# A change to a kernel

A Trainium2 kernel in raw Bass. Each change is traced through the code before it is run; then its result is given, and at the end why.

## The inputs

From the reference program:

~~~python
D_MODEL = 1024
BATCH = 1
SEQ = 1024
DEPTH = 2
DEC_BATCH = 1
DEC_SEQ = 256
PAST_LEN = 128
N_MIXERS = 2
N_CONV_LAYERS = (DEPTH + 1) // 2
N_ATTN_LAYERS = DEPTH // 2
CONV_WIDTH = 31
N_HEADS = 16
HEAD_DIM = D_MODEL // N_HEADS
N_KV_HEADS = 4
GROUP = N_HEADS // N_KV_HEADS
WINDOW = 128
BLOCK = 128
D_FF = 2752
FFN_CONV_WIDTH = 3
LN_EPS = 1e-5
NEG_BIG = -1e30
DEEPNORM_ALPHA = (2.0 * DEPTH) ** 0.25
DEEPNORM_BETA = (8.0 * DEPTH) ** -0.25
kernel_name = "hybrid_conformer_swa_convffn_encoder"
_drawn_inputs = setup_inputs
def setup_inputs(seed: int = 0) -> dict:
    key = jax.random.key(seed)
    ks = jax.random.split(key, 32)
    D, F, KVD = D_MODEL, D_FF, N_KV_HEADS * HEAD_DIM
    nA, nB = N_CONV_LAYERS, N_ATTN_LAYERS
    def nrm(k, shape, scale):
        return jax.random.normal(k, shape, jnp.float32) * scale
    def gain(k, shape):
        return 1.0 + nrm(k, shape, 0.02)
    beta = DEEPNORM_BETA
    w_k = nrm(ks[10], (nB, D, KVD), D ** -0.5)
    w_v = nrm(ks[11], (nB, D, KVD), D ** -0.5 * beta)
    return {
        "x_prompt": nrm(ks[0], (BATCH, SEQ, D), 1.0),
        "x_sample": nrm(ks[1], (DEC_BATCH, DEC_SEQ, D), 1.0),
        "conv_w_pw1": nrm(ks[2], (nA, D, 2 * D), D ** -0.5),
        "conv_b_pw1": nrm(ks[3], (nA, 2 * D), 0.02),
        "conv_w_dw": nrm(ks[4], (nA, CONV_WIDTH, D), CONV_WIDTH ** -0.5),
        "conv_b_dw": nrm(ks[5], (nA, D), 0.02),
        "conv_norm_g": gain(ks[6], (nA, D)),
        "conv_norm_b": nrm(ks[7], (nA, D), 0.02),
        "conv_w_pw2": nrm(ks[8], (nA, D, D), D ** -0.5 * beta),
        "conv_b_pw2": nrm(ks[9], (nA, D), 0.02),
        "attn_w_q": nrm(ks[12], (nB, D, N_HEADS * HEAD_DIM), D ** -0.5),
        "attn_w_kv": jnp.concatenate([w_k, w_v], axis=-1),
        "attn_w_o": nrm(ks[13], (nB, N_HEADS * HEAD_DIM, D), D ** -0.5 * beta),
        "attn_sink": nrm(ks[14], (nB, N_HEADS), 0.5),
        "ffn_w_up": nrm(ks[15], (DEPTH, D, 2 * F), D ** -0.5),
        "ffn_w_dw": nrm(ks[16], (DEPTH, FFN_CONV_WIDTH, 2 * F), FFN_CONV_WIDTH ** -0.5),
        "ffn_b_dw": nrm(ks[17], (DEPTH, 2 * F), 0.02),
        "ffn_w_down": nrm(ks[18], (DEPTH, F, D), F ** -0.5 * beta),
        "ln_mix_g": gain(ks[19], (DEPTH, D)),
        "ln_mix_b": nrm(ks[20], (DEPTH, D), 0.02),
        "ln_ffn_g": gain(ks[21], (DEPTH, D)),
        "ln_ffn_b": nrm(ks[22], (DEPTH, D), 0.02),
    }
def setup_inputs(seed=0):
    import zlib
    import numpy as np
    out = dict(_drawn_inputs(seed))
    spreads = {}
    factors = {'conv_b_pw1': 8.0,
     'conv_b_dw': 6.591,
     'conv_norm_g': 22.647,
     'conv_norm_b': 24.206,
     'conv_b_pw2': 21.607,
     'attn_sink': 8.0,
     'ffn_b_dw': 6.666}
    for name, (base, spread) in spreads.items():
        noise = np.random.default_rng([zlib.crc32(name.encode()), seed]).standard_normal(out[name].shape)
        drawn = base * np.exp(spread * noise) if base else spread * noise
        out[name] = __import__('jax').numpy.asarray(drawn.astype(out[name].dtype))
    for name, factor in factors.items():
        out[name] = (out[name] * factor).astype(out[name].dtype)
    return out
~~~

## The kernel

This version passes the check below. Parts that the changes do not touch are left out, as marked.

~~~python
from contextlib import ExitStack
import concourse.bass as bass
from concourse import mybir
F32 = mybir.dt.float32
F32R = mybir.dt.float32r
I32 = mybir.dt.int32
ALU = mybir.AluOpType
ACT = mybir.ActivationFunctionType
AX_X = mybir.AxisListType.X
P = 128
HALF = 512
RAW = 4
RING = 8
class Count:
# ... lines 15 to 18 left out
    def one(self):
        self.n += 1
        return 1
    def now(self):
        return self.loop + self.n
    def rounds(self, engine, count, body, per_round):
        body(0, True)
        before = self.n
# ... lines 27 to 29 left out
        assert self.n == before + per_round, (self.n - before, per_round)
        self.n, self.loop = before + (count - 1) * per_round, 0
def trunk(nc, w, out_prompt, out_sample, residual_dram):
    D = w["x_prompt"].shape[2]
    S0, S1 = w["x_prompt"].shape[1], w["x_sample"].shape[1]
    T = S0 + S1
    TT = T // P
    KT = D // P
    T0 = S0 // P
    TAPS = w["conv_w_dw"].shape[1]
    PAD = TAPS // 2
    NKV = 4
    NH = w["attn_sink"].shape[1]
    GROUP = NH // NKV
    HD = D // NH
    KVD = NKV * HD
    F = w["ffn_w_down"].shape[1]
    FT = F // P
# ... lines 48 to 54 stand in the diff
    FAR = 1.0e35
    CHUNKS = [(0, HALF), (HALF, HALF), (S0, S1)]
    assert S0 == 2 * HALF and S1 <= HALF and FR == 64 and D == 2 * HALF and HD == 64
    GROUPS = (FT - 1) // 2
    assert 2 * GROUPS + 1 == FT and GROUPS % 2 == 0
    CONV_COLS = 2 * FT + 1
    UNIT = 2
    B_PW1 = 0
# ... lines 63 to 74 left out
    assert len(DOWN_AT) == GROUPS + 1
# ... lines 76 to 81 left out
    with ExitStack() as ctx:
        def sb(name, shape, dt=F32, where=ctx):
            return where.enter_context(nc.sbuf_tensor(name, shape, dt))
        def sem(name):
            return ctx.enter_context(nc.semaphore(name))
# ... lines 87 to 95 left out
        raw = sb("raw_pieces", [P, RAW, HALF])
        WH = sb("w_hi", [P, RING, HALF], F32R)
        WL = sb("w_lo", [P, RING, HALF], F32R)
        ident = sb("ident", [P, P])
        ffn_tab = sb("ffn_conv_table", [P, DEPTH, 4, CONV_COLS])
        chan = sb("channel_table", [P, 5, KT])
        stats = sb("stats", [P, 2, 2, 6])
        mv = sb("mean_var", [P, TT, 2])
        std = sb("std", [P, TT])
        rstd = sb("rstd", [P, TT])
# ... lines 106 to 109 left out
        with ExitStack() as a:
            WIDE = PAD + S0 + PAD + S1 + PAD
            glu = sb("glu", [P, 2, WIDE], where=a)
            glu_hi = sb("glu_hi", [P, WIDE], F32R, where=a)
            glu_lo = sb("glu_lo", [P, WIDE], F32R, where=a)
            acc = sb("conv_acc", [P, 2, S0 + PAD + S1], where=a)
            diag = sb("tap_diagonals", [P, 2, PE_TAPS, P], F32R, where=a)
            conv_tab = sb("conv_table", [P, KT, TAPS], where=a)
# ... lines 118 to 120 left out
            last_lo = sb("last_tap_lo", [P, MORE_TAPS + PE_TAPS], where=a)
        with ExitStack() as a:
            normed = sb("conv_normed", [P, TT, D], where=a)
# ... lines 124 to 128 left out
        OUT_AT = [0, HALF - 1, S0, T]
        OUT_MAX = HALF + 1
        with ExitStack() as a:
            h_first = [sb("h_hi_third", [P, HW], F32R, where=a), sb("h_lo_third", [P, HW], F32R, where=a)]
            HR = sb("h_rest", [P, HW], F32R, where=a)
            h_slot = [[sb(f"h_{part}_{i}", [P, HW], F32R, where=a) for part in ("hi", "lo")] for i in range(2)]
# ... lines 135 to 137 left out
        HH, HL = ([h_slot[0][i], h_slot[1][i], h_first[i]] for i in range(2))
# ... lines 139 to 155 left out
        conv = y[:].rearrange("p t d -> p (t d)").rearrange("p (k t) -> p k t", k=KT)
        act_out = y[:, TT - 2:TT, :].rearrange("p b (k t) -> p b k t", t=P)
        q_sb = conv
        bank = [ctx.enter_context(nc.psum_tensor(f"bank{i}", [P, HALF], F32)) for i in range(8)]
# ... lines 160 to 170 left out
        vec_step = sem("vec_step")
        act_passed = sem("act_passed")
        turned = sem("tile_turned")
        turned_hi = sem("turned_hi")
        turned_lo = sem("turned_lo")
        pw1_done = sem("pw1_done")
        sig_ready = sem("sig_ready")
        glu_done = sem("glu_done")
        glu_hi_ready = sem("glu_hi_ready")
        glu_lo_ready = sem("glu_lo_ready")
        diag_ready = sem("diagonals_ready")
# ... lines 182 to 187 stand in the diff
        cn_turned = sem("conv_normed_turned")
        silu_ready = sem("silu_ready")
        silu_hi = sem("silu_hi")
        silu_lo = sem("silu_lo")
        std_ready = sem("std_ready")
        conv_var = sem("conv_variances_ready")
        conv_std = sem("conv_deviations_ready")
        var_ready = sem("var_ready")
# ... lines 196 to 238 left out
        def cols(t):
            return slice(t * P, (t + 1) * P)
        def tap_columns(ch, side):
            n = CHUNKS[ch][1]
            if ch == 1:
                return [(slice(2, n + 1), slice(0, n - 1))] if side < 0 else [(slice(0, n), slice(0, n))]
            m = OUT_AT[ch + 1] - OUT_AT[ch]
            return [(slice(1, m), slice(0, m - 1))] if side < 0 else [(slice(0, n - 1), slice(1, n))]
# ... lines 247 to 256 left out
        def _(sp):
# ... lines 258 to 304 left out
            for n in range(2):
                for k in range(KT):
                    row_piece(B_PW2 + n * KT + k, w["conv_w_pw2"][0, cols(k), n * HALF:(n + 1) * HALF])
            def ffn_pieces(layer):
                up, down, base = w["ffn_w_up"][layer], w["ffn_w_down"][layer], FFN_BASE[layer]
                def down_pieces(g):
                    for j in range(4):
                        row_piece(base + DOWN_AT[g] + j, down[cols(2 * g + j % 2), (j // 2) * HALF:(j // 2 + 1) * HALF])
# ... lines 313 to 318 left out
                for half in range(2):
                    paired_piece(base + UP_AT[FT] + half, rest, half)
                down_pieces(GROUPS - 1)
                for n in range(2):
                    p = base + DOWN_AT[GROUPS] + 2 * n
                    row_piece(p, down[cols(FT - 1), n * HALF:(n + 1) * HALF])
                    slot_free(p + 1)
                    for s in range(2):
                        sp.dma_start(raw[s * FR:(s + 1) * FR, (p + 1) % RAW, :],
                                     down[FT * P:F, n * HALF:(n + 1) * HALF]).then_inc(raw_landed[(p + 1) % RAW], 16)
# ... lines 329 to 334 left out
            for c in range(KT):
                for half in range(2):
                    paired_piece(B_Q + 2 * c + half, q_cols[:, :, c // GROUP, :, c % GROUP, :], half)
            o_rows = w["attn_w_o"][0].rearrange("(rr s r d) n -> rr s r d n", rr=2, s=2, r=GROUP)
            for n in range(2):
                for k in range(KT):
                    p = B_O + n * KT + k
                    slot_free(p)
                    for s in range(2):
                        sp.dma_start(raw[s * HD:(s + 1) * HD, p % RAW, :],
                                     o_rows[k // GROUP, s, k % GROUP, :, n * HALF:(n + 1) * HALF]
# ... lines 346 to 349 left out
                sp.dma_start(out_rows[t], y[:, t, :]).then_inc(out_stored, 16)
            sp.wait_ge(out_stored, 16 * TT)
        ATT = [(n, rr, par) for n in range(TT) for rr in range(2) for par in range(2)]
        def key_blocks(n):
            lo, hi = (0, T0) if n < T0 else (T0, TT)
            return range(max(lo, n - 1), min(hi, n + 2))
        KEYS_TO = [sum(len(key_blocks(n)) for n, _, _ in ATT[:i]) for i in range(len(ATT) + 1)]
        SCORE_BANKS = (0, 1, 7)
        N_TABLE_DMAS = 8 * DEPTH + 6
        V_TAPS = TAPS - PE_TAPS
        EARLY = 4
# ... lines 361 to 370 stand in the diff
        N_PROJ = 2 * TT
        GAINS_BY = [32, 64, 96, 128]
        GAIN_ROWS = [(gain[:], shift[:]), [rows[:, :, T - P:T] for rows in rows_mid], (gain[:], shift[:]),
                     (gain_end[:], shift_end[:])]
        TURN_BANK = [[4, 6, 4, 6, 4, 6, 4, 6, 4, 4], [0, 6, 0, 6, 0, 6, 4, 6, 4, 6], [0] * TT,
                     [0, 6, 0, 6, 0, 6, 4, 6, 4, 6]]
        GLU_COL = [PAD, PAD + HALF, PAD + S0 + PAD]
        H_CHUNK = [min(ch for ch in range(3) if (t + 1) * P <= OUT_AT[ch + 1]) for t in range(TT)]
# ... lines 379 to 396 left out
        for t in range(TT):
            NORM_ORDER_V += [("add", t), ("stats", t)] + ([("low", t - 1)] if t else []) + [("norm", t)]
# ... lines 399 to 403 left out
        def _(pool):
            step = Count()
            pool.memset(ident[:], 0.0).then_inc(pool_step, step.one())
            pool.wait_ge(pool_step, step.now())
            pool.affine_select(out=ident[:], in_=ident[:], compare_op=ALU.not_equal, fill=1.0, base=0,
                               pattern=[[-1, P]], channel_multiplier=1).then_inc(consts_ready, 1)
            pool.memset(eps[:, 0:1], EPS).then_inc(pool_step, step.one())
# ... lines 411 to 421 left out
            pool.iota(dist_i[:], pattern=[[-1, 3 * P]], base=P, channel_multiplier=1).then_inc(pool_step, step.one())
            pool.wait_ge(pool_step, step.now())
            pool.tensor_copy(dist[:], dist_i[:]).then_inc(pool_step, step.one())
            pool.wait_ge(pool_step, step.now())
            pool.affine_select(out=dist[:], in_=dist[:], compare_op=ALU.is_ge, fill=FAR, base=0,
                               pattern=[[1, 3 * P]], channel_multiplier=-1).then_inc(pool_step, step.one())
            pool.wait_ge(pool_step, step.now())
# ... lines 429 to 445 left out
            def normalise_half(i):
                nk, b = len(key_blocks(ATT[i][0])) * P, i % 3
                pool.wait_ge(recip_ready, i + 1)
                for r in range(GROUP // 2, GROUP):
                    ins = pool.tensor_scalar(probs[:, b, r, 0:nk], probs[:, b, r, 0:nk], srec[:, b, r:r + 1],
                                             None, ALU.mult)
                ins.then_inc(probs_ready_pool, 1)
# ... lines 453 to 467 left out
            for t in range(TT):
                pool.wait_ge(out_normed, t + 1)
                pool.tensor_tensor(y[:, t, :], y[:, t, :], shift_end[:], ALU.add).then_inc(out_ready, 1)
        @block.tensor
        def _(pe):
            owed = [False]
            def product(out, left, right, first, last, uses=0):
                mm = pe.matmul(out, left[0], right[0], start=first, stop=False)
                if owed[0]:
                    mm.then_inc(piece_used, 1)
                pe.matmul(out, left[0], right[1], start=False, stop=False)
                owed[0] = bool(uses)
                return pe.matmul(out, left[1], right[0], start=False, stop=last)
# ... lines 481 to 484 left out
            def wblock(p, k):
                s = (p + k // 4) % RING
                c = slice((k % 4) * P, (k % 4 + 1) * P)
                return WH[:, s, c], WL[:, s, c]
            def xpart(k, c0, n):
                return XH[:, k, c0:c0 + n], XL[:, k, c0:c0 + n]
            def turn_tile(use, t):
# ... lines 492 to 494 left out
                for half in range(2):
                    if before:
                        pe.wait_ge(turned_lo, 2 * (TT * use + before[-1]) + half + 1)
                    for j in range(4):
                        mm = pe.transpose(bank[TURN_BANK[use][t] + half][:, cols(j)],
                                          y[:, t, cols(4 * half + j)], ident[:])
                    mm.then_inc(turned, 1)
# ... lines 502 to 505 left out
            for t in range(TILES_TO[0]):
                turn_x(t)
            def turn_tables():
                pe.wait_ge(consts_ready, 3)
                pe.wait_ge(tables_landed, 16 * N_TABLE_DMAS)
                pe.wait_ge(turned_lo, 2 * TILES_TO[1])
                for layer in range(DEPTH):
                    for tap in range(4):
                        o = (4 * layer + tap) * CONV_COLS
                        mm = pe.transpose(bank[6][:, o:o + CONV_COLS], ffn_rows[:, layer, tap, :],
                                          ident[0:CONV_COLS, 0:CONV_COLS])
                mm.then_inc(tab_turned, 1)
                for k in range(KT):
                    mm = pe.transpose(bank[7][:, k * TAPS:(k + 1) * TAPS], conv_rows[:, cols(k)],
                                      ident[0:TAPS, 0:TAPS])
                mm.then_inc(tab_turned, 1)
                n = 5 * KT
                pe.transpose(bank[7][:, KT * TAPS:KT * TAPS + n], chan_rows[:, :], ident[0:n, 0:n]
                             ).then_inc(tab_turned, 1)
            def back_tile(t):
                pe.wait_ge(cn_ready, t + 1)
                if t >= 2:
                    pe.wait_ge(silu_ready, t - 1)
                for k in range(KT):
                    mm = pe.transpose(bank[4 + 2 * (t % 2) + k // 4][:, cols(k % 4)], normed[:, t, cols(k)],
                                      ident[:])
                mm.then_inc(cn_turned, 1)
            def pair_chunk(p, left, right, c0, n, last_chunk, between={}):
                for b, q in ((left, p), (right, p + UNIT)):
                    for k in range(KT):
                        between.get(KT * (q > p) + k, lambda: None)()
                        mm = product(bank[b][:, 0:n], wblock(q, k), xpart(k, c0, n),
                                     k == 0, k == KT - 1, uses=last_chunk and k % 4 == 3)
                return mm
            def conv_taps(c, i, first, more=0):
                hi, lo = last_glu if more else (glu_hi, glu_lo)
                pe.wait_ge(diag_ready, i * 2 + c + 1)
# ... lines 543 to 554 stand in the diff
                for c in range(2):
                    for ch, (c0, n) in enumerate(CHUNKS):
                        s = 3 * c + ch
                        if first and c == 0:
                            pe.wait_ge(turned_lo, 2 * TILES_TO[ch])
                        if ch == 0:
                            pe.wait_ge(piece_split, i * 8 + 4 * c + 2)
                        if not first or s >= 3:
                            pe.wait_ge(glu_done, i * 6 + s - 2)
                        turns = [range(TILES_TO[0], TILES_TO[1]), range(TILES_TO[1], TT)]
                        between = {}
                        if first and c == 0 and ch < 2:
# ... lines 567 to 571 left out
                        pair_chunk(B_PW1 + 4 * c, 2 * ch, 2 * ch + 1, c0, n, ch == 2, between
                                   ).then_inc(pw1_done, 1)
                    if c == 1:
                        conv_taps(0, i, first)
                    elif not first:
                        conv_taps(1, i - 1, False)
            rounds(KT // 2, pw1_round)
            conv_taps(1, KT // 2 - 1, False, more=MORE_TAPS)
            def turn_conv(t, k):
                return pe.transpose(bank[2 * (t % 2) + k // 4][:, cols(k % 4)], conv[:, k, cols(t)], ident[:])
            pe.wait_ge(conv_done, KT - 1)
# ... lines 583 to 593 stand in the diff
            def projection_bank(use, n, t):
                if n == 0:
                    if t >= 8:
                        pe.wait_ge(proj_kept, N_PROJ * use + t - 7)
                    return bank[t % 8]
                pe.wait_ge(proj_kept, N_PROJ * use + (t + 3 if t < 4 else TT + t - 3))
                return bank[2 + t % 4]
            def project(base, use, n, k, t):
                p = base + n * KT + k
                out = projection_bank(use, n, t) if k == 0 else bank[t % 8 if n == 0 else 2 + t % 4]
                pe.wait_ge(piece_split, p + 1)
                mm = product(out[:, :], xpart(k, t * P, P), (WH[:, p % RING, :], WL[:, p % RING, :]),
                             k == 0, k == KT - 1, uses=(t == TT - 1))
                if k == KT - 1:
                    mm.then_inc(proj_done, 1)
# ... lines 609 to 633 left out
            def ffn(layer, use):
# ... lines 635 to 639 left out
                def up_chunk_ready(f, ch):
# ... lines 641 to 645 left out
                    if f == 0:
                        pe.wait_ge(turned_lo, 2 * (TT * use + TILES_TO[ch]))
# ... lines 648 to 651 left out
                def up_tile(f):
                    for ch, (x0, n) in enumerate(CHUNKS):
# ... lines 654 to 656 left out
                        for part in range(2):
                            p = base + UP_AT[f] + UNIT * part
                            for k in range(KT):
                                between.get(KT * part + k, lambda: None)()
                                mm = product(bank[2 * (s % 2) + part][:, 0:n], wblock(p, k),
                                             (XH[:, k, x0:x0 + n], XL[:, k, x0:x0 + n]),
                                             k == 0, k == KT - 1, uses=(ch == 2 and k % 4 == 3))
                        mm.then_inc(ffn_up, 1)
                def up_rest():
                    p = base + UP_AT[FT]
                    for ch, (x0, n) in enumerate(CHUNKS):
                        s = 3 * FT + ch
                        up_chunk_ready(FT, ch)
                        for k in range(KT):
                            mm = product(bank[2 * (s % 2)][:, 0:n], wblock(p, k),
                                         (XH[:, k, x0:x0 + n], XL[:, k, x0:x0 + n]),
                                         k == 0, k == KT - 1, uses=(ch == 2 and k % 4 == 3))
                        mm.then_inc(ffn_up, 1)
# ... lines 675 to 678 left out
                def down_pair(g):
                    for n in range(2):
                        p = base + DOWN_AT[g] + 2 * n
                        pe.wait_ge(piece_split, p + 2)
                        for t in range(TT):
# ... lines 684 to 686 left out
                            for j in range(2):
                                q, h = (p + j) % RING, (2 * g + j) % 3
                                mm = product(out[:, :], (HH[h][:, cols(t)], HL[h][:, cols(t)]),
                                             (WH[:, q, :], WL[:, q, :]), j == 0, j == 1, uses=(t == TT - 1))
                            mm.then_inc(down_done, 1)
                def last_down(t):
# ... lines 693 to 695 left out
                    for n in range(2):
# ... lines 697 to 701 left out
                        mm = pe.matmul(out[:, :], HR[:, cols(t)], WH[:, q, :], start=False, stop=False)
                        if owed[0]:
                            mm.then_inc(piece_used, 1)
# ... lines 705 to 724 left out
            def channel_projection(p, ch):
                c0, n = CHUNKS[ch]
                out = take_bank()
                pe.wait_ge(piece_split, p + 2)
                for k in range(KT):
                    mm = product(out[:, 0:n], wblock(p, k), xpart(k, c0, n),
                                 k == 0, k == KT - 1, uses=(ch == 2 and k % 4 == 3))
                mm.then_inc(qkv_done, 1)
            def v_projection(t):
                out = take_bank()
                pe.wait_ge(piece_split, B_KV + 4)
                for k in range(KT):
                    q, c = (B_KV + k // 2) % RING, slice((k % 2) * KVD, (k % 2 + 1) * KVD)
                    mm = product(out[:, 0:KVD], xpart(k, t * P, P), (WH[:, q, c], WL[:, q, c]),
                                 k == 0, k == KT - 1, uses=(t == TT - 1 and k % 2 == 1))
                mm.then_inc(qkv_done, 1)
            last_down = ffn(0, 1)
            for what, j in END_ORDER:
# ... lines 743 to 746 left out
                else:
                    pe.wait_ge(turned_lo, 2 * (TT * 2 + (TILES_TO[j[1]] if what == "k" else j + 1)))
# ... lines 749 to 755 left out
            def scores(i):
                n, rr, par = ATT[i]
                kb = key_blocks(n)
                half = slice(par * HD, (par + 1) * HD)
# ... lines 760 to 769 left out
            for i, (n, rr, par) in enumerate(ATT):
# ... lines 771 to 775 left out
                for j in range(len(kb)):
                    for r in range(GROUP):
                        mm = pe.transpose(bank[2 + j][:, cols(r)], probs[:, i % 3, r, cols(j)], ident[:])
                    mm.then_inc(probs_turned, 1)
# ... lines 780 to 795 left out
        def _(act):
# ... lines 797 to 800 left out
            def load_x(first, end):
                for t in range(first, end):
# ... lines 803 to 809 left out
            def deviation(ln, t):
                act.wait_ge(var_ready, TT * ln + t + 1)
                act.activation(std[:, t:t + 1], mv[:, t, 1:2], ACT.Sqrt, bias=eps[:, 1 if ln else 0:][:, 0:1]
# ... lines 813 to 816 left out
            def x_high(use, t):
                for half in range(2):
                    act.wait_ge(turned, 2 * (TT * use + t) + half + 1)
                    act.activation(XH[:, 4 * half:4 * half + 4, cols(t)],
                                   bank[TURN_BANK[use][t] + half][:].rearrange("p (k t) -> p k t", t=P), ACT.Copy
# ... lines 822 to 835 left out
            def diagonals(c, i):
                act.sem_inc(act_passed, 1)
                for part, table in enumerate((tap_hi[:].bitcast(F32), tap_lo[:])):
                    for j in range(PE_TAPS):
                        ins = act.activation(diag[:, part, j, :], ident[:], ACT.Copy,
                                             scale=table[:, bass.ds(i * 2 + c, 1), j])
                ins.then_inc(diag_ready, 1)
            def keep_taps(c, i, first, from_ch=0, to_ch=3):
                for ch, (c0, n) in list(enumerate(CHUNKS))[from_ch:to_ch]:
                    u = 3 * c + ch
                    act.wait_ge(taps_done, i * 6 + u + 1)
                    if ch == 0 and not first:
                        act.wait_ge(conv_done, i * 2 + c - 1)
                    act.sem_inc(act_passed, 1)
# ... lines 850 to 861 stand in the diff
                        s = 3 * c + ch
                        act.wait_ge(pw1_done, i * 6 + s + 1)
                        act.sem_inc(act_passed, 1)
                        act.activation(conv[:, bass.ds(i * 2 + c, 1), c0:c0 + n], bank[2 * ch + 1][:, 0:n],
# ... lines 866 to 878 stand in the diff
                    elif not first:
                        keep_taps(1, i - 1, i == 1)
                    act.wait_ge(glu_done, i * 6 + 3 * c + 3)
                    act.activation(glu_hi[:], glu[:, c, :], ACT.Copy).then_inc(glu_hi_ready, 1)
                    diagonals(c, i)
            pw1_round(0, True)
            pw1_round(1, False)
            with act.Fori(2, KT // 2 - 1) as i:
                pw1_round(i, False)
            pw1_round(KT // 2 - 1, False, last=True)
            for t in range(TT):
                act.wait_ge(ct_turned, t + 1)
                for half in range(2):
                    ins = act.activation(normed[:, t, half * HALF:(half + 1) * HALF],
                                         bank[2 * (t % 2) + half][:], ACT.Copy)
                ins.then_inc(ct_kept, 1)
                if t in (EARLY + 1, TT - 1):
                    t0, t1 = (0, EARLY) if t == EARLY + 1 else (EARLY, TT)
                    act.wait_ge(conv_var, t1)
                    act.activation(std[:, t0:t1], mv[:, t0:t1, 1], ACT.Sqrt, bias=eps[:, 0:1]).then_inc(conv_std, 1)
            for t in range(TT):
                act.wait_ge(cn_turned, t + 1)
                if t >= 2:
                    act.wait_ge(silu_lo, t - 1)
                for k in range(KT):
                    ins = act.activation(act_out[:, t % 2, k, :], bank[4 + 2 * (t % 2) + k // 4][:, cols(k % 4)],
                                         ACT.Silu, bias=chan[:, 2, k:k + 1], scale=chan[:, 1, k:k + 1])
                ins.then_inc(silu_ready, 1)
                act.wait_ge(silu_ready, t + 1)
                act.activation(XH[:, :, cols(t)], act_out[:, t % 2, :, :], ACT.Copy).then_inc(silu_hi, 1)
# ... lines 909 to 915 left out
            def ffn(layer, use):
                f0, d0 = ffn_before(layer)
                def chunk(f, ch):
                    s, n = 3 * f + ch, OUT_AT[ch + 1] - OUT_AT[ch]
                    tab = lambda tap, part: ffn_tab[:, layer, tap, 2 * FT if f == FT else f + FT * part:][:, 0:1]
# ... lines 921 to 924 left out
                    for part, to in enumerate((gb, ub) if f < FT else (gb,)):
                        source, first = bank[2 * (s % 2) + part], 1 if ch == 1 else 0
                        if ch == 0:
                            act.activation(edge[:, part, :], source[:, HALF - 2:HALF], ACT.Copy).then_inc(ffn_edge, 1)
                        elif ch == 1:
                            act.wait_ge(ffn_edge, 2 * (FT_ALL * layer + f) + part + 1 - layer)
                            act.activation(to[:, 0:1], edge[:, part, 1:2], ACT.Identity,
                                           scale=tab(1, part), bias=tab(3, part))
                        ins = act.activation(to[:, first:n], source[:, 0:n - first], ACT.Identity,
                                             scale=tab(1, part), bias=tab(3, part))
                    ins.then_inc(ffn_mid, 1)
# ... lines 936 to 961 left out
            def keep(out, n, scale=1.0):
                nonlocal unit
                act.wait_ge(qkv_done, unit + 1)
                act.activation(out, bank[2 + unit % 2][:, 0:n], ACT.Copy, scale=scale).then_inc(qkv_kept, 1)
                unit += 1
            for what, j in END_ORDER_S:
# ... lines 968 to 972 left out
                elif what == "k":
                    c0, n = CHUNKS[j[1]]
# ... lines 975 to 991 left out
            for i, (n, rr, par) in enumerate(ATT):
                for j in range(len(key_blocks(n))):
# ... lines 994 to 997 left out
                    act.activation(probsT[:, u % 2, :], bank[2 + j][:, :], ACT.Copy).then_inc(probs_T_kept, 1)
# ... lines 999 to 1011 left out
        def _(dve):
            vs = Count()
            def norm_stats(ln, t, written):
                dve.wait_ge(*written)
                for half in range(2):
                    dve.bn_stats(stats[:, t % 2, half, :], y[:, t, half * HALF:(half + 1) * HALF]
                                 ).then_inc(vec_step, vs.one())
                dve.wait_ge(vec_step, vs.now())
                dve.bn_aggr(mv[:, t, :], stats[:, t % 2, :, :]).then_inc(var_ready, 1)
            def norm_apply(ln, t):
# ... lines 1022 to 1027 left out
                dve.scalar_tensor_tensor(out=tile, in0=tile, scalar=mv[:, t, 0:1], in1=gain_row,
                                         op0=ALU.subtract, op1=ALU.mult).then_inc(vec_step, vs.one())
                dve.wait_ge(std_ready, TT * ln + t + 1)
                dve.reciprocal(rstd[:, t:t + 1], std[:, t:t + 1]).then_inc(vec_step, vs.one())
                dve.wait_ge(vec_step, vs.now())
                dve.scalar_tensor_tensor(out=tile, in0=tile, scalar=rstd[:, t:t + 1], in1=shift_row,
                                         op0=ALU.mult, op1=ALU.add).then_inc(ln_ready, 1)
            def x_low(use, t):
                for half in range(2):
                    k = slice(4 * half, 4 * half + 4)
                    dve.wait_ge(turned_hi, 2 * (TT * use + t) + half + 1)
                    dve.tensor_tensor(XL[:, k, cols(t)],
                                      bank[TURN_BANK[use][t] + half][:].rearrange("p (k t) -> p k t", t=P),
                                      XH[:, k, cols(t)].bitcast(F32), ALU.subtract).then_inc(turned_lo, 1)
# ... lines 1042 to 1047 left out
            dve.tensor_copy(conv_tab[:].rearrange("p k t -> p (k t)"), bank[7][:, 0:KT * TAPS]).then_inc(tab_kept, 1)
            dve.tensor_copy(chan[:].rearrange("p v k -> p (v k)"), bank[7][:, KT * TAPS:(TAPS + 5) * KT]
                            ).then_inc(tab_kept, 1)
            dve.wait_ge(tab_kept, 3)
            last_taps = conv_tab[:, KT - 1, V_TAPS - MORE_TAPS:TAPS]
            dve.tensor_copy(tap_hi[:], conv_tab[:, :, V_TAPS:TAPS]).then_inc(tab_kept, 1)
            dve.tensor_copy(last_hi[:], last_taps).then_inc(tab_kept, 1)
            dve.wait_ge(tab_kept, 5)
            dve.tensor_tensor(tap_lo[:], conv_tab[:, :, V_TAPS:TAPS], tap_hi[:].bitcast(F32), ALU.subtract
# ... lines 1057 to 1059 left out
            dve.memset(glu[:], 0.0).then_inc(vec_step, vs.one())
            dve.memset(acc[:], 0.0).then_inc(vec_step, vs.one())
            dve.wait_ge(vec_step, vs.now())
            dve.wait_ge(tab_kept, 5)
            def glu_low(c, i, parts=(glu_hi[:], glu_lo[:])):
                dve.wait_ge(glu_hi_ready, i * 2 + c + 1)
                dve.tensor_tensor(parts[1], glu[:, c, :], parts[0].bitcast(F32), ALU.subtract
                                  ).then_inc(glu_lo_ready, 1)
            def conv_taps(c, i, between=lambda: None, taps=V_TAPS):
                tap = lambda k: conv_tab[:, bass.ds(i * 2 + c, 1), k]
                dve.wait_ge(acc_ready, i * 6 + 3 * c + 3)
                n = S0 + PAD + S1
                for k in range(taps - 1):
                    if k > 0:
                        dve.wait_ge(vec_step, vs.now())
                    dve.scalar_tensor_tensor(out=acc[:, c, :], in0=glu[:, c, k:k + n], scalar=tap(k),
                                             in1=acc[:, c, :], op0=ALU.mult, op1=ALU.add
                                             ).then_inc(vec_step, vs.one())
                    if k == 3:
                        between()
                dve.wait_ge(vec_step, vs.now())
                k = taps - 1
                for c0, n, a0 in ((0, S0, 0), (S0, S1, S0 + PAD)):
                    ins = dve.scalar_tensor_tensor(
                        out=conv[:, bass.ds(i * 2 + c, 1), c0:c0 + n], in0=glu[:, c, a0 + k:a0 + k + n],
                        scalar=tap(k), in1=acc[:, c, a0:a0 + n], op0=ALU.mult, op1=ALU.add)
                ins.then_inc(conv_done, 1)
            def conv_round(i, first, last=False):
                for c in range(2):
                    if not first:
                        dve.wait_ge(conv_done, i * 2 + c - 1)
                    for ch, (c0, n) in enumerate(CHUNKS):
                        s = 3 * c + ch
                        dve.wait_ge(sig_ready, i * 6 + s + 1)
                        dve.scalar_tensor_tensor(
                            out=glu[:, c, GLU_COL[ch]:GLU_COL[ch] + n], in0=bank[2 * ch][:, 0:n],
                            scalar=chan[:, 3, bass.ds(i * 2 + c, 1)],
                            in1=conv[:, bass.ds(i * 2 + c, 1), c0:c0 + n],
                            op0=ALU.add, op1=ALU.mult).then_inc(glu_done, 1)
                    if last and c == 1:
                        glu_low(1, i, last_glu)
                        conv_taps(0, i)
                    elif c == 1:
                        conv_taps(0, i, lambda: glu_low(1, i))
                    elif first:
                        glu_low(0, 0)
                    else:
# ... lines 1107 to 1113 stand in the diff
                    dve.bn_stats(stats[:, t % 2, half, :], normed[:, t, half * HALF:(half + 1) * HALF]
                                 ).then_inc(vec_step, vs.one())
                dve.wait_ge(vec_step, vs.now())
                dve.bn_aggr(mv[:, t, :], stats[:, t % 2, :, :]).then_inc(conv_var, 1)
            def conv_deviations(part):
                t0, t1 = ((0, EARLY), (EARLY, TT))[part]
                dve.wait_ge(conv_std, part + 1)
                dve.reciprocal(rstd[:, t0:t1], std[:, t0:t1]).then_inc(vec_step, vs.one())
                dve.wait_ge(vec_step, vs.now())
                dve.wait_ge(conv_var, t1)
            def silu_low(t):
                dve.wait_ge(silu_hi, t + 1)
                dve.tensor_tensor(XL[:, :, cols(t)], act_out[:, t % 2, :, :], XH[:, :, cols(t)].bitcast(F32),
                                  ALU.subtract).then_inc(silu_lo, 1)
            def conv_norm(t):
                dve.tensor_scalar(normed[:, t, :], normed[:, t, :], mv[:, t, 0:1], rstd[:, t:t + 1],
                                  ALU.subtract, ALU.mult).then_inc(cn_ready, 1)
            for t in range(EARLY + 3):
                conv_stats(t)
            conv_deviations(0)
            for t in range(EARLY):
                conv_norm(t)
                if EARLY + 3 + t < TT:
                    conv_stats(EARLY + 3 + t)
            conv_deviations(1)
            for t in range(TT):
                if t + EARLY < TT:
                    conv_norm(t + EARLY)
                silu_low(t)
            def out_projection(use, ln):
                def add(n, t):
                    m, half = n * TT + t, slice(n * HALF, (n + 1) * HALF)
                    dve.wait_ge(proj_done, N_PROJ * use + m + 1)
                    dve.tensor_tensor(y[:, t, half], y[:, t, half], bank[t % 8 if n == 0 else 2 + t % 4][:], ALU.add
                                      ).then_inc(proj_kept, 1)
                for t in range(TT):
                    dve.wait_ge(res_landed[t], 16 * (use + 1))
                    if use == 0:
                        dve.wait_ge(bias_landed, 16)
                        dve.scalar_tensor_tensor(out=y[:, t, :], in0=y[:, t, :], scalar=ALPHA,
                                                 in1=pw2_bias[:], op0=ALU.mult, op1=ALU.add
                                                 ).then_inc(vec_step, vs.one())
                        dve.wait_ge(vec_step, vs.now())
                    add(0, t)
                for what, t in NORM_ORDER_V:
                    if what == "add":
                        add(1, t)
                    elif what == "stats":
                        norm_stats(ln, t, (proj_kept, N_PROJ * use + TT + t + 1))
                    elif what == "norm":
# ... lines 1164 to 1166 left out
            def ffn(layer, use):
                f0, d0 = ffn_before(layer)
                def taps(f, ch):
                    s, n = 3 * f + ch, OUT_AT[ch + 1] - OUT_AT[ch]
                    tab = lambda tap, part: ffn_tab[:, layer, tap, 2 * FT if f == FT else f + FT * part:][:, 0:1]
# ... lines 1172 to 1175 left out
                    for part in parts:
                        if ch == 1:
                            dve.scalar_tensor_tensor(
                                out=bufs[part][:, 0:2], in0=edge[:, part, :], scalar=tab(0, part),
                                in1=bufs[part][:, 0:2], op0=ALU.mult, op1=ALU.add).then_inc(vec_step, vs.one())
                        for to, at in before:
                            dve.scalar_tensor_tensor(
                                out=bufs[part][:, to], in0=bank[2 * (s % 2) + part][:, at], scalar=tab(0, part),
                                in1=bufs[part][:, to], op0=ALU.mult, op1=ALU.add).then_inc(vec_step, vs.one())
                    for part in parts:
                        dve.wait_ge(vec_step, vs.now() - (len(before) + (ch == 1) if f < FT and part == 0 else 0))
                        for to, at in after:
                            ins = dve.scalar_tensor_tensor(
                                out=bufs[part][:, to], in0=bank[2 * (s % 2) + part][:, at], scalar=tab(2, part),
                                in1=bufs[part][:, to], op0=ALU.mult, op1=ALU.add)
                        ins.then_inc(ffn_gc if f < FT and part == 0 else ffn_conv, 1)
# ... lines 1192 to 1201 left out
                def low(f, ch):
# ... lines 1203 to 1206 left out
                    hi = (HH[f % 3] if f < FT else HR)[0:rows, to]
                    lo = HL[f % 3][:, to] if f < FT else HR[FR:P, to]
# ... lines 1209 to 1214 left out
                def add_down(m, t, n):
                    dve.wait_ge(down_done, d0 + m + 1)
                    half = slice(n * HALF, (n + 1) * HALF)
# ... lines 1218 to 1258 left out
                else:
                    for t in range(TT + 1):
# ... lines 1261 to 1268 left out
                        if t >= 1:
                            dve.wait_ge(std_ready, TT * use + t)
                            dve.reciprocal(rstd[:, t - 1:t], std[:, t - 1:t]).then_inc(inverse_ready, 1)
# ... lines 1272 to 1275 left out
            dve.scalar_tensor_tensor(out=dist[:], in0=dist[:], scalar=-1.0, in1=dist[:], op0=ALU.mult,
                                     op1=ALU.max).then_inc(vec_step, vs.one())
            dve.wait_ge(vec_step, vs.now())
            def biased_scores(i):
# ... lines 1280 to 1285 left out
                for r in range(GROUP):
                    u = GROUP * i + r
                    dve.wait_ge(score_done, u + 1)
                    dve.scalar_tensor_tensor(out=probs[:, b, r, 0:nk], in0=dist[:, d0:d0 + nk],
                                             scalar=-SLOPES[h0 + r], in1=bank[SCORE_BANKS[u % 3]][:, 0:nk],
                                             op0=ALU.mult, op1=ALU.add).then_inc(score_kept, 1)
                dve.wait_ge(score_kept, GROUP * (i + 1))
                dve.tensor_reduce(nmax[:, b, :], probs[:, b, :, 0:nk], AX_X, ALU.max).then_inc(vec_step, vs.one())
                dve.wait_ge(vec_step, vs.now())
                dve.tensor_tensor(nmax[:, b, :], nmax[:, b, :], sink[:, h0:h0 + GROUP], ALU.max
                                  ).then_inc(vec_step, vs.one())
                dve.wait_ge(vec_step, vs.now())
                dve.tensor_scalar(nmax[:, b, :], nmax[:, b, :], -1.0, None, ALU.mult).then_inc(vec_step, vs.one())
                dve.wait_ge(vec_step, vs.now())
                dve.tensor_tensor(sexp[:, b, :], nmax[:, b, :], sink[:, h0:h0 + GROUP], ALU.add
                                  ).then_inc(max_ready, 1)
            def normalise(i):
# ... lines 1303 to 1307 left out
                dve.tensor_tensor(ssum[:, b, :], ssum[:, b, :], sexp[:, b, :], ALU.add).then_inc(vec_step, vs.one())
                dve.wait_ge(vec_step, vs.now())
                dve.reciprocal(srec[:, b, :], ssum[:, b, :]).then_inc(recip_ready, 1)
                dve.wait_ge(recip_ready, i + 1)
                for r in range(GROUP // 2):
                    ins = dve.tensor_scalar(probs[:, b, r, 0:nk], probs[:, b, r, 0:nk], srec[:, b, r:r + 1],
                                            None, ALU.mult)
                ins.then_inc(probs_ready, 1)
# ... lines 1316 to 1357 left out
~~~

## The check

Each version is built for the chip and then run in the instruction-level simulator with its race detector on. The run must end, and the outputs must be finite and agree with the reference within bounds. A version can fail by a data race, a semaphore race, a deadlock, NaN or inf, wrong values, a read of memory that it has not written, or a refusal by the build. The simulator fills memory that was never written with NaN and refuses most reads of bytes that still belong to an earlier tile.

## Change 1, to the kernel above

~~~diff
--- before.py
+++ after.py
@@ -48,7 +48,7 @@
     FR = F - FT * P
     DEPTH = w["ffn_w_up"].shape[0]
     PE_TAPS = 8
-    MORE_TAPS = 16
+    MORE_TAPS = 18
     ALPHA = (2.0 * DEPTH) ** 0.25
     EPS = 1e-5
     SLOPES = [2.0 ** (-8.0 * (h + 1) / NH) for h in range(NH)]
@@ -182,6 +182,7 @@
         taps_done = sem("taps_done")
         acc_ready = sem("acc_ready")
         conv_done = sem("conv_done")
+        last_done = sem("last_channels_chunk_done")
         ct_turned = sem("conv_tile_turned")
         ct_kept = sem("conv_tile_kept")
         cn_ready = sem("conv_normed_ready")
@@ -361,10 +362,15 @@
         LAST_TAPS = MORE_TAPS + PE_TAPS
         TILES_TO = [(c0 + n) // P for c0, n in CHUNKS]
         def last_diag(j):
-            where = slice(None), j // TILES_TO[0], cols(j % TILES_TO[0])
+            if j < EARLY_DIAGS:
+                where = slice(None), j // TILES_TO[0], cols(j % TILES_TO[0])
+            else:
+                where = slice(None), j - EARLY_DIAGS, cols(TILES_TO[0])
             return XH[where], XL[where]
         LAST_ROW = KT - 2
-        assert (LAST_TAPS - 1) // TILES_TO[0] < LAST_ROW
+        EARLY_DIAGS = LAST_ROW * TILES_TO[0]
+        LAST_BANK = [7, 6, 5]
+        assert LAST_TAPS - EARLY_DIAGS <= LAST_ROW
         last_glu = [part[:].rearrange("p k t -> p (k t)")[:, LAST_ROW * XW:LAST_ROW * XW + WIDE] for part in (XH, XL)]
         FT_ALL = FT + 1
         N_DOWN = 20 * (GROUPS + 1)
@@ -543,12 +549,15 @@
                 pe.wait_ge(glu_lo_ready, i * 2 + c + 1)
                 for ch, (c0, n) in enumerate(CHUNKS):
                     u = 3 * c + ch
-                    if not first or u >= 2:
+                    out = bank[LAST_BANK[ch] if more else 6 + u % 2]
+                    if more and ch == 2:
+                        pe.wait_ge(sig_ready, i * 6 + 6)
+                    elif not first or u >= 2:
                         pe.wait_ge(acc_ready, i * 6 + u - 1)
                     for j in range(-more, PE_TAPS):
                         at = GLU_COL[ch] - PAD + V_TAPS + j
                         left = last_diag(more + j) if more else (diag[:, 0, j, :], diag[:, 1, j, :])
-                        mm = product(bank[6 + u % 2][:, 0:n], left, (hi[:, at:at + n], lo[:, at:at + n]),
+                        mm = product(out[:, 0:n], left, (hi[:, at:at + n], lo[:, at:at + n]),
                                      j == -more, j == PE_TAPS - 1)
                     mm.then_inc(taps_done, 1)
             def pw1_round(i, first):
@@ -583,11 +592,12 @@
             for t in range(2):
                 for k in range(KT - 1):
                     turn_conv(t, k)
-            pe.wait_ge(conv_done, KT)
+            pe.wait_ge(last_done, 1)
             for t in range(2):
                 turn_conv(t, KT - 1).then_inc(ct_turned, 1)
             for t in range(2, TT):
                 pe.wait_ge(ct_kept, t - 1)
+                pe.wait_ge(last_done, sum(t >= e for e in TILES_TO) + 1)
                 for k in range(KT):
                     mm = turn_conv(t, k)
                 mm.then_inc(ct_turned, 1)
@@ -850,12 +860,12 @@
                     a0 = GLU_COL[ch] - PAD
                     act.activation(acc[:, c, a0:a0 + n], bank[6 + u % 2][:, 0:n], ACT.Identity,
                                    bias=chan[:, 0, bass.ds(i * 2 + c, 1)]).then_inc(acc_ready, 1)
-            def last_diagonals():
+            def last_diagonals(j0, j1):
                 tables = last_hi[:].bitcast(F32), last_lo[:]
                 for part, table in enumerate(tables):
-                    for j in range(LAST_TAPS):
+                    for j in range(j0, j1):
                         ins = act.activation(last_diag(j)[part], ident[:], ACT.Copy, scale=table[:, j:j + 1])
-                ins.then_inc(diag_ready, 1)
+                return ins
             def pw1_round(i, first, last=False):
                 for c in range(2):
                     for ch, (c0, n) in enumerate(CHUNKS):
@@ -866,13 +876,13 @@
                                        ACT.Sigmoid, bias=chan[:, 4, bass.ds(i * 2 + c, 1)]
                                        ).then_inc(sig_ready, 1)
                         if last and s == 3:
-                            last_diagonals()
+                            last_diagonals(0, EARLY_DIAGS)
                     if last and c == 1:
                         keep_taps(0, i, first, 0, 1)
                         act.wait_ge(glu_done, i * 6 + 6)
                         act.activation(last_glu[0], glu[:, c, :], ACT.Copy).then_inc(glu_hi_ready, 1)
+                        last_diagonals(EARLY_DIAGS, LAST_TAPS).then_inc(diag_ready, 1)
                         keep_taps(0, i, first, 1, 3)
-                        keep_taps(1, i, first)
                         return
                     if c == 1:
                         keep_taps(0, i, first)
@@ -1107,7 +1117,25 @@
                         conv_taps(1, i - 1, lambda: glu_low(0, i))
             vs.rounds(dve, KT // 2 - 1, conv_round, 2 * (V_TAPS - 1))
             conv_round(KT // 2 - 1, False, last=True)
-            conv_taps(1, KT // 2 - 1, taps=V_TAPS - MORE_TAPS)
+            def last_channels(a0, n, chunks):
+                tap = lambda k: conv_tab[:, KT - 1, k:k + 1]
+                part = acc[:, 1, a0:a0 + n]
+                dve.tensor_scalar(part, glu[:, 1, a0:a0 + n], tap(0), chan[:, 0, KT - 1:KT], ALU.mult, ALU.add
+                                  ).then_inc(vec_step, vs.one())
+                for k in range(1, V_TAPS - MORE_TAPS):
+                    dve.wait_ge(vec_step, vs.now())
+                    dve.scalar_tensor_tensor(out=part, in0=glu[:, 1, a0 + k:a0 + k + n], scalar=tap(k), in1=part,
+                                             op0=ALU.mult, op1=ALU.add).then_inc(vec_step, vs.one())
+                dve.wait_ge(vec_step, vs.now())
+                for ch in chunks:
+                    c0, m = CHUNKS[ch]
+                    at = GLU_COL[ch] - PAD
+                    dve.wait_ge(taps_done, 3 * (KT - 1) + ch + 1)
+                    dve.tensor_tensor(conv[:, KT - 1, c0:c0 + m], acc[:, 1, at:at + m], bank[LAST_BANK[ch]][:, 0:m],
+                                      ALU.add).then_inc(last_done, 1)
+            dve.wait_ge(conv_done, KT - 2)
+            last_channels(0, HALF, [0])
+            last_channels(HALF, HALF + PAD + S1, [1, 2])
             def conv_stats(t):
                 dve.wait_ge(ct_kept, t + 1)
                 for half in range(2):
~~~

### Trace

1. The diff, hunk by hunk:
   - `MORE_TAPS` goes 16 to 18.
   - A semaphore `last_done` is added.
   - `last_diag` gets a second region of XH/XL for j >= `EARLY_DIAGS`, and `LAST_BANK = [7, 6, 5]` is added.
   - PE `conv_taps` uses `LAST_BANK` when `more`, and its third chunk waits on `sig_ready`.
   - The PE turning of `conv` waits on `last_done` per chunk instead of `conv_done` KT.
   - ACT `last_diagonals(j0, j1)` is issued in two parts, and `keep_taps(1, ...)` of the last round goes.
   - DVE `last_channels` replaces the last `conv_taps`; it writes `acc[:, 1]`, reads `glu[:, 1]`, `conv_tab`, `chan` and banks 7, 6, 5, and writes `conv[:, 7]`.

2. Numbers: KT=8, TT=10, PAD=15, TAPS=31, V_TAPS=23. LAST_TAPS=26, TILES_TO=[4,8,10], LAST_ROW=6, EARLY_DIAGS=24. The new assert is 26-24=2 <= 6. PE taps run j=-18..7, so tap 23+j is 5..30. DVE takes k=0..4. `last_taps` starts at column 5 and is 26 wide, which matches `last_diag(0)` being tap 5. `last_lo` is sized by the constants; the allocation of `last_hi` is left out.

3. Do the diagonals overwrite inputs of pw1 still to be read? j=0..23 go to rows 0..5, columns 0..511, after `pw1_done` 22 (s=3), the last read of chunk 0. j=24,25 go to rows 0,1, columns 512..639. They follow `act.wait_ge(glu_done, i * 6 + 6)` = 24, hence all six pw1 chunks. `last_glu` starts at row 6, so no overlap. Closed.

4. `diag_ready`: seven increments from `diagonals`, and the eighth on the last late diagonal. PE waits for 3*2+1+1=8. The early diagonals come before it in ACT's queue, which the Trainium skill's tensor engine page calls strict FIFO, so the eighth increment covers them.

5. PSUM banks of the last products, i=3.
   - u=3: bank 7, waits `acc_ready` 20, which covers u=0 and u=1 of channel 6; the old user of bank 7 was u=1.
   - u=4: bank 6, waits 21, covering u=2.
   - u=5: bank 5, waits `sig_ready` 24, the sigmoid of s=5 that read bank 5.
   - `acc_ready` now ends at 21, and no printed wait needs more.
   - The next user is `back_tile`, behind `cn_ready`, issued by DVE after its adds have been issued and with semaphore waits in between on that queue.
   
   No bank conflict appears.

6. Counts on DVE. `taps_done` waits are 22, 23, 24; PE gives 18+3+1=22 through 24. `last_channels(0, 512, [0])` reads `glu` columns 0..515. `last_channels(512, 783, [1, 2])` reads columns 512..1298 of 1325. `tensor_scalar` takes two fp32 pointer scalars, which share a dtype. The add has one PSUM input and one SBUF input. Legal. `acc[:, 1]` was last used by channel 5, covered by `conv_done` KT-2=6. The old bias add is now in the `tensor_scalar`.

7. Could a cycle arise? ACT's `keep_taps(0, 3, ..., 0, 1)` needs `taps_done` 19, which PE gives in its round 3 before it asks for `diag_ready` 8. PE's turning needs `last_done` 1, given by DVE after `taps_done` 22. No cycle in the printed lines.

8. The turning of `conv[:, 7]`: t=0..3 read columns 0..511, needing `last_done` 1; t=4..7 need 2; t=8,9 need 3. `sum(t >= e for e in TILES_TO) + 1` gives exactly that. The reads of `conv` are ordered.

9. The removed wait did more, though. Formerly `pe.wait_ge(conv_done, KT)` stood before every `ct_turned`, so ACT's first write to `normed` followed all of DVE's tap work. What does `normed` occupy? `glu`, `glu_hi`, `glu_lo`, `acc`, `diag`, `conv_tab` are entered in one `ExitStack() as a`, which closes. `normed` is then entered first in the next stack, so it takes the same freed bytes. Relative to the start, per partition:
   - `glu` 2*1325*4 = 10600: 0..10599, with `glu[:, 1]` at 5300..10599.
   - `glu_hi` and `glu_lo`, 5300 each, to 21199.
   - `acc` 2*1295*4 = 10360: to 31559, with `acc[:, 1]` from 26380.
   - `diag` 8192, then `conv_tab` 992, to 40743.
   - `normed` 40960, with tile t at 4096t.
   
   Alignment may shift these by some bytes, not by kilobytes.

10. Run the first trips. DVE finishes chunk 0, `last_done` = 1, and starts `last_channels(512, 783, ...)`: five dependent passes reading `glu[:, 1, 512 + k ...]`, bytes from 5300+2048 = 7348. PE, released by `last_done` 1, issues `turn_conv(0, 7)` and `turn_conv(1, 7)`, `ct_turned` = 2. ACT then writes `normed[:, 1, :]`, bytes 4096..8191. These cover columns 512..722 of `glu[:, 1]`, which DVE is reading. Does any wait stand between? ACT has only `act.wait_ge(ct_turned, t + 1)`; its other waits are older. PE's is `last_done` 1. DVE's second pass waits on `vec_step` and `taps_done`, neither coming from the `normed` writes. Nothing orders the pair.

11. More of the same: t=2 writes 8192..12287, the rest of `glu[:, 1]`, also under `last_done` 1. t=7 writes 28672..32767 under `last_done` 2, while the chunk 2 add reads `acc[:, 1, 1039:]` from byte 30536. A reversed allocator direction would instead put tile 0 over `conv_tab`, whose taps the second pass also reads.

12. Likelihood in time: the second pass is five operations of 783 columns and two adds, several microseconds. By the scalar page of the Trainium skill an ACTIVATE of 512 columns takes well under a microsecond, so ACT reaches tile 1 during the pass. The overlap is actual as well as unordered.

13. Counts, banks and diagonals close. The reuse of the freed convolution buffers by `normed` lost its guard with the wait on `conv_done` KT. The forecast is a race between ACT's writes of `normed` and DVE's reads of `glu`, found before any comparison of values. The remaining doubt is in the left-out allocation lines.

Verdict before the run: it fails with a data race (chance of passing: 8 in 100).

### Result

The version failed with a data race.

~~~text
RaceCondition: Single-core race (core 0)
WRITE(conv_normed) without proper synchronization with prior op READ(glu) which is DVE instruction #236, but this WRITE is only synchronized with DVE instructions through #235.
Prior Instruction I-21597 : DVE TensorScalarPtr out=[dt.float32@conv_acc_set+1807:[[2590, 128], [1, 783]]] in=[dt.float32@glu_set+1837:[[2650, 128], [1, 783]], dt.float32@conv_table_set+217:[[248, 128], [1, 1]], dt.float32@channel_table_set+7:[[40, 128], [1, 1]]] op0=AluOpType.mult reverse0=False op1=AluOpType.add reverse1=False apply_transpose=False is_tensor_scalar_addr=False is_scalar_tensor_tensor=False is_tensor_tensor_scan=False negate_second_output=False  update:S[vec_step]++1
Current Instruction I-18233 : ACT Activation out=[dt.float32@conv_normed_set+1536:[[10240, 128], [1, 512]]] in=[dt.float32@bank3_set:[[512, 128], [1, 512]], 0, 1, 0] func=ActivationFunctionType.Copy  update:S[conv_tile_kept]++1
~~~

## Trying a fix

Steps 9 and 10 found it. Current write, `conv_normed_set+1536`, is tile 1's second half, elements 1536..2047; DVE #236 reads glu elements 1837..2619. `last_done` 1 covers only #235. ACT needs `last_done` 3 before tile 1, which also closes step 11's `acc` overlap; tile 0 touches only finished `glu[:, 0]`.

~~~diff
--- before.py
+++ after.py
@@ -899,4 +899,6 @@
             for t in range(TT):
                 act.wait_ge(ct_turned, t + 1)
+                if t == 1:
+                    act.wait_ge(last_done, 3)
                 for half in range(2):
                     ins = act.activation(normed[:, t, half * HALF:(half + 1) * HALF],
~~~

The third `last_done` increment follows every DVE read of `glu[:, 1]`, `acc[:, 1]` and `conv_tab`, so tiles 1 to 9 become ordered. No cycle: DVE needs only `taps_done` 24, which PE gives before any turning, and exactly three increments exist. Early turning and the copy of tile 0 stay. The risk left is a race or a stale `conv_done` 8 wait in omitted lines that the first race hid. Chance of passing: 86 in 100.

The patched version passed the check.

The pass confirms that the wait for `last_done` 3 before tile 1 orders the reuse; the patched version was not run on a chip. It cures the fault, with more order than needed: a wait for `last_done` 2 before tile 1 would do, since both adds come after the last read of `glu[:, 1]`. The try says that its wait also closes the `acc` overlap of step 11, but for tile 7 that was already ordered. After the copy of tile 5, ACT waits for `conv_var` 4, and DVE gives it only after `last_channels` has run for all chunks. So tiles 6 to 9 needed no new wait. The forecast says "Early turning and the copy of tile 0 stay": tiles 0, 1 and 2 can still be turned early, but tile 3 waits for `ct_kept` 2, hence for all three chunks.

## Why change 1 failed

The deciding rule, that unsynchronised engines sharing memory are a real hazard, comes from the Trainium skill's architecture overview. In the passing kernel `pe.wait_ge(conv_done, KT)` stood before every `ct_turned`, so no copy into `normed` could begin until DVE had finished its taps. A chip would be exposed to overwritten `glu` values; not run there.

The trace in hindsight. The forecast was right, and steps 9 and 10 decided it. The result settles the doubt of step 13 about left-out allocation lines as far as `normed` and `glu` go: they do overlap. Of the further pairs of step 11, tile 2 over `glu[:, 1]` is not named by the message; in the patched version the one wait before tile 1 stands ahead of it in ACT's queue. The other, tile 7 over `acc[:, 1]`, is no race: step 11 counts only `last_done` 2 and misses `act.wait_ge(conv_var, t1)`, which ACT passes after tile 5 and which orders tile 7 after the chunk 2 add. The timing in step 12 was an estimate and remains unmeasured.

To carry over. When one wait for a whole result is split into waits per chunk, check what else the old wait guarded, above all a later buffer that takes over the bytes of one still being read for the remaining chunks.
